# A change to a kernel

A Trainium2 kernel in raw Bass. Each change is traced through the code before it is run; then its result is given, and at the end why.

## The inputs

From the reference program:

~~~python
D_MODEL = 1024
BATCH = 1
SEQ = 256
DEPTH = 1
POOL_WIDTH = D_MODEL // 2
POOL_WINDOWS = (2, 4, 8, 16)
POOL_GROUPS = len(POOL_WINDOWS)
POOL_GC = POOL_WIDTH // POOL_GROUPS
HEAD_DIM = 64
ATTN_HEADS = (D_MODEL // 2) // HEAD_DIM
ATTN_WIDTH = ATTN_HEADS * HEAD_DIM
MOBA_BLOCK = 256
MOBA_TOPK = 3
QUERY_CHUNK = 64
ROPE_THETA = 500000.0
ROT_DIM = HEAD_DIM // 4
N_BRANCH = 2
IN_WIDTH = 2 * POOL_WIDTH + 4 * ATTN_WIDTH + N_BRANCH * D_MODEL
EPS = 1e-6
D_MIX = D_MODEL
RET_HEADS = 4
RET_DK = 128
RET_DV = 128
RET_CHUNK = 128
NSA_HEADS = 8
NSA_KV_GROUPS = 2
NSA_HPG = NSA_HEADS // NSA_KV_GROUPS
NSA_DH = 64
CMP_LEN = 32
CMP_STRIDE = 16
CMP_HID = 256
SEL_BLOCK = 64
SEL_TOPN = 16
WINDOW = 512
Q_BLOCK = 128
FORCED_SCORE = 1e9
ROPE_THETA_2 = 10000.0
PEER_HEADS = 8
PEER_NKEYS = 128
PEER_EXPERTS = PEER_NKEYS * PEER_NKEYS
PEER_TOPK = 16
PEER_DQ = 256
PEER_DHALF = PEER_DQ // 2
PEER_TOK_BLOCK = 128
NORM_EPS = 1e-6
KV_COLS = NSA_KV_GROUPS * NSA_DH
def setup_inputs(seed=0):
    out = dict(first_inputs(seed))
    for name, value in second_inputs(seed + 1).items():
        if name != "x":
            out[name + "_2"] = value
    return out
def setup_inputs(seed=0):
    import zlib
    import numpy as np
    out = dict(_drawn_inputs(seed))
    spreads = {}
    factors = {'b_ada': 8.0,
     'g_norm': 5.375,
     'pool_scale': 4.367,
     'b_ada_2': 3.038,
     'g_norm_mix_2': 7.641,
     'pe_cmp_k_2': 8.0,
     'pe_cmp_v_2': 7.079,
     'w_cmp_k1_2': 3.254,
     'b_cmp_k1_2': 8.0,
     'w_cmp_k2_2': 3.15,
     'b_cmp_v1_2': 40.959,
     'g_norm_ffn_2': 6.717,
     'g_norm_final_2': 7.839}
    for name, (base, spread) in spreads.items():
        noise = np.random.default_rng([zlib.crc32(name.encode()), seed]).standard_normal(out[name].shape)
        drawn = base * np.exp(spread * noise) if base else spread * noise
        out[name] = __import__('jax').numpy.asarray(drawn.astype(out[name].dtype))
    for name, factor in factors.items():
        out[name] = (out[name] * factor).astype(out[name].dtype)
    return out
~~~

## The kernel

This version passes the check below. Parts that the changes do not touch are left out, as marked.

~~~python
from contextlib import ExitStack
import numpy as np
import concourse.bass as bass
from concourse import mybir
F32 = mybir.dt.float32
F32R = mybir.dt.float32r
U32 = mybir.dt.uint32
ALU = mybir.AluOpType
ACT = mybir.ActivationFunctionType
AX = mybir.AxisListType.X
P = 128
T = 256
NT = T // P
D = 1024
# ... lines 15 to 17 left out
PANEL = C * 512
SLOTS = 4
H = 8
NEG = -1e30
LOWEST = -3e38
NCMP = 15
K16 = 16
# ... lines 25 to 37 stand in the diff
STREAM += [("ada1", 2, PANEL, "dve"), ("ada1", 3, PANEL, "dve"), ("ada1", 0, PANEL, "row"), ("ada1", 1, PANEL, "dve")]
STREAM += [("in1", 2, PANEL, "pe"), ("in1", 3, PANEL, "pe")]
# ... lines 40 to 50 left out
AT = {(name, i): n for n, (name, i, _, _) in enumerate(STREAM)}
ADA = [n for n, s in enumerate(STREAM) if s[3] == "dve"]
ROWS = [n for n, s in enumerate(STREAM) if s[3] == "row"]
START = 3
BLOCK_ONE = sum(n < AT["out1", 0] for n in ADA)
# ... lines 56 to 70 left out
    def high(name, i, halves=(0, 1)):
# ... lines 72 to 79 left out
    def heads(first, count, later, small={}, lag=1):
# ... lines 81 to 146 left out
    gate = ADA[-2:]
    piece = lambda k, first, last: [("sum", gate[k], c) for c in range(first, last)]
    both = lambda i: [("proj", "in2", i, t) for t in range(NT)]
# ... lines 150 to 230 left out
for k, (n, half) in enumerate(UNITS):
# ... lines 232 to 239 left out
def tables():
    f = np.float32
    tok = np.arange(T, dtype=f)
    def rope(theta, rot):
        inv = f(theta) ** (-np.arange(0, rot, 2, dtype=f) / f(rot))
        ang = (tok[:, None] * inv[None, :]).astype(f)
        both = np.stack([np.cos(ang), np.sin(ang)], 1).astype(f)
# ... lines 247 to 258 left out
    ok = (np.arange(NCMP)[None, None, :] * 16 + 31 <= (np.arange(NT)[None, :, None] * P + p[:, None, None]))
    bmask = (p[:, None] // 16 == np.arange(8)[None, :])
    sel = ((p[:, None] == np.arange(P)[None, :] % 16) & (p[:, None] < NCMP))
# ... lines 262 to 268 stand in the diff
        for t in range(T):
            lo = max(t + 1 - w, 0)
# ... lines 271 to 275 left out
    for xs in (parts, keep):
        at = 0
# ... lines 278 to 281 left out
def program(nc, d, out):
    offsets = d["offsets"]
    with ExitStack() as ctx:
# ... lines 285 to 288 left out
        sem = lambda name: ctx.enter_context(nc.semaphore(name))
        G = sb("G", P * T)
# ... lines 291 to 294 left out
        gateA, gfin, gateB = (rows[:, k * D:(k + 1) * D] for k in range(3))
        n_tab, n_keep = d["tab"].shape[1], d["keep"].shape[1]
        tab = sb("tab", n_tab + 1024)
        keep = sb("keep", n_keep)
        small = sb("small", 744)
        TMP = SLOTS * PANEL
        HALF = PANEL // 2
        over = lambda name, first, off, cols: nc.alloc_sbuf_tensor_at(name, [P, cols], F32R, offset=address[first] + 4 * off)
        gs_r = over("gs_r", "x", 0, 4 * T)
# ... lines 304 to 311 left out
        def view(tensor, off, *dims):
            n = int(np.prod(dims))
            v = tensor[:, off:off + n]
            if len(dims) == 1:
                return v
            names = "abcd"[:len(dims)]
            sizes = {names[k]: dims[k] for k in range(1, len(dims))}
# ... lines 319 to 325 stand in the diff
        ident, ones = table("ident"), table("ones")
        rope1 = table("rope1", 2, NT, 8)
        ropeR = table("ropeR", 2, NT, 64)
# ... lines 329 to 352 left out
        pbuf = [rtm(384 * k, 384) for k in range(2)] + [rows[:, 0:384]]
# ... lines 354 to 391 left out
        sq = col(4)
# ... lines 393 to 400 left out
        eq = tmp(11776, H, K16, K16)
        tv = tmp(13824, H, K16)
        tju = tmp(13952, H, K16)
# ... lines 404 to 409 stand in the diff
        w_low = [view(x, 512 * k, BATCH, P) for k in range(2)]
# ... lines 411 to 423 stand in the diff
        ps = ps[0:2] + [pair[1 + b // 2][:, (b % 2) * 512:(b % 2) * 512 + 512] for b in range(4)] + ps[2:4]
        wpair = [view(pair[1 + b], 0, BATCH, 2, P) for b in range(2)]
# ... lines 426 to 438 left out
        var_ready, rstd_ready, xn_ready = sem("var_ready"), sem("rstd_ready"), sem("xn_ready")
# ... lines 440 to 449 left out
        ret_p, ret_done, gn_var, gn_rstd = sem("ret_p"), sem("ret_done"), sem("gn_var"), sem("gn_rstd")
        sel_ready = sem("sel_ready")
# ... lines 452 to 458 stand in the diff
        up_high_ready, m_high_ready = sem("up_high_ready"), sem("m_high_ready")
        x1_high_ready, x1_low_ready = sem("x1_high_ready"), sem("x1_low_ready")
        h_high_ready, h_low_ready = sem("h_high_ready"), sem("h_low_ready")
        col_done, gelu_done = sem("col_done"), sem("gelu_done")
# ... lines 463 to 465 left out
        w_done, w_copied, z_done = sem("w_done"), sem("w_copied"), sem("z_done")
        gs_high, gs_low = sem("gs_high"), sem("gs_low")
        gate_in, gate_step, gate_full = sem("gate_in"), sem("gate_step"), sem("gate_full")
# ... lines 469 to 475 stand in the diff
            if before:
                eng.wait_ge(freed[b], before)
# ... lines 478 to 480 left out
        def bank_read(eng, s):
            b, n, _, _ = USE[s]
            eng.wait_ge(full[b], n)
# ... lines 484 to 486 left out
        def evacuated(eng, s):
            eng.wait_ge(freed[USE[s][0]], USE[s][3])
        def wait_panel(eng, n, halves=(0, 1)):
# ... lines 490 to 492 left out
        def panel_used(eng, n):
            if STREAM[n][3] == "dve":
                eng.wait_ge(acc_ready, ADA.index(n) + 1)
            elif STREAM[n][3] == "row":
                eng.wait_ge(row_full, ROWS.index(n) + 1)
            else:
                b, count, _, _ = USE[LAST_USE[n]]
                eng.wait_ge(full[b], count)
        def chained(eng, semaphore):
# ... lines 502 to 506 left out
            def link(ins):
                eng.wait_ge(semaphore, mark(ins))
            return link, mark
        i16p = ps[6][:, 0:16 * K16].rearrange("p (g k) -> p g k", g=16)
        rank_p = ps[6][:, 384:512].bitcast(U32).rearrange("p (h k) -> p h k", h=H)
# ... lines 512 to 518 stand in the diff
            at = (n % SLOTS) * PANEL
            if STREAM[n][0] in ("poolup", "attnup"):
                cols = slice(half * 512, (half + 1) * 512)
# ... lines 522 to 528 left out
        def unit_done(eng, k):
            if isinstance(UNIT_END[k], int):
                eng.wait_ge(split_part, UNIT_END[k])
# ... lines 532 to 534 left out
        def wait_low(eng, k):
            if k in POOL_UNITS:
                eng.wait_ge(split_low, 4 * (POOL_UNITS.index(k) + 1))
            else:
                eng.wait_ge(split_low_dve, DVE_UNITS.index(k) + 1)
        turned = [s for s in STEPS if s[0] == "mT"]
        def turned_high(eng, s):
            eng.wait_ge(m_high_ready, turned.index(s) + 1)
        def wq_half(h):
            n = AT[("wq", h // 2)]
            part = slice((h % 2) * HALF, (h % 2 + 1) * HALF)
            at = (n % SLOTS) * PANEL + (h % 2) * HALF
            high = view(wq_high_r, ((h + 1) % 3) * HALF, HALF)
            return n, slot[n % SLOTS][:, part], high, view(wq_low_r, at, HALF)
        def with_weights(j):
# ... lines 550 to 555 stand in the diff
        @block.sync
        def _(sp):
            sp.dma_start(c1, d["c1"]).then_inc(first_in, 16)
            loads = [(keep[:, :], d["keep"]), (c2, d["c2"]), (b1c, d["b1"]), (b2c, d["b2"]),
                     (gcol, d["g"]), (pe, d["pe"]), (cb1, d["cb1"])]
            for n, (name, i, cols, user) in enumerate(STREAM):
# ... lines 562 to 564 left out
                for half in range(2):
                    part = slice(half * (cols // 2), (half + 1) * (cols // 2))
                    sp.dma_start(slot[n % SLOTS][:, part], src[:, part]).then_inc(panel_in[n % SLOTS][half], 16)
                if n == 0:
                    sp.dma_start(xv, d["x"]).then_inc(x_in, 16)
                    for dst, src in loads:
                        sp.dma_start(dst, src).then_inc(consts_in, 16)
                if n == SLOTS:
                    sp.dma_start(tab[:, 0:n_tab], d["tab"]).then_inc(tables_in, 16)
                    sp.dma_start(gateA, d["gate1"].partition_broadcast(P)).then_inc(tables_in, 16)
                    sp.dma_start(gateB, d["gate3"].partition_broadcast(P)).then_inc(tables_in, 16)
                    sp.dma_start(gfin, d["gfin1"].partition_broadcast(P)).then_inc(tables_in, 16)
                if n == 2 * SLOTS:
                    sp.dma_start(band, d["band"]).then_inc(band_in, 16)
                    sp.dma_start(wgrp, d["wgrp"]).then_inc(band_in, 16)
                    sp.dma_start(pscale, d["pscale"].partition_broadcast(P)).then_inc(band_in, 16)
            sp.wait_ge(ring_free, 1)
            for s in range(RAW):
                sp.dma_start(raw[:, s, :], d["down"][s]).then_inc(raw_in[s], 16)
            sp.dma_start(out, xv).then_inc(x_saved, 16)
            for n in range(RAW, 2 * P):
# ... lines 586 to 594 stand in the diff
                        sp.wait_ge(w_done, NB)
                    else:
                        sp.wait_ge(gate_step, 4 * k)
                    half = slice((k % 2) * 2048, (k % 2 + 1) * 2048)
                    sp.dma_start(tab[:, 0:2048], d["ada2"][10 + k // 2][:, half]).then_inc(gate_in, 16)
            sp.wait_ge(col_done, P + 64)
# ... lines 601 to 608 stand in the diff
            sp.wait_ge(stored, 16 * 2 * NT)
        @block.gpsimd
        def _(pool):
# ... lines 612 to 614 left out
            pool.tensor_scalar(ss, ss, 1.0 / D, EPS, ALU.mult, ALU.add).then_inc(var_ready, 1)
            pool.wait_ge(var_ready, 1)
            pool.tensor_tensor(rstd, ss, half_neg[:, 0:2], ALU.pow).then_inc(rstd_ready, 1)
# ... lines 618 to 625 left out
            for t in range(NT):
                pool.wait_ge(var_ready, 2 + t)
                pool.tensor_tensor(r_pair[:, t], v_pair[:, t], half_neg[:, 0:2], ALU.pow).then_inc(rstd_ready, 1)
# ... lines 629 to 638 left out
            for u in range(43, 46):
                unit_low(u)
# ... lines 641 to 652 stand in the diff
            act.wait_ge(x_in, 16)
            for t in range(NT):
                ins = nc.scalar.activation(xn[0][:, t, :], xv[:, t, :], ACT.Square, accum_out=ss[:, t:t + 1])
            ins.then_inc(squares, 1)
            act.wait_ge(rstd_ready, 1)
            for t in range(NT):
                nc.scalar.activation(xn[0][:, t, :], xv[:, t, :], ACT.Copy, scale=rstd[:, t:t + 1]).then_inc(xn_ready, 1)
            act.wait_ge(row_full, 1)
            nc.scalar.activation(row, ps[6][0:1, :], ACT.Copy).then_inc(row_copied, 1)
            act.wait_ge(consts_in, 16 * 7)
# ... lines 663 to 669 stand in the diff
                ins.then_inc(sexp, 1)
            def x0_high_part(t, half):
                evacuated(act, ("xT", 0, t, half))
                c, tok = slice(4 * half, 4 * half + 4), slice(t * P, (t + 1) * P)
                nc.scalar.activation(x0_high[:, c, tok], hT[0][:, c, tok], ACT.Copy).then_inc(x0_high_ready, 1)
# ... lines 675 to 699 left out
            for s in STEPS:
# ... lines 701 to 704 left out
                elif kind == "xT" and s[1] > 0:
# ... lines 706 to 709 left out
                    dst, ready = (x1_high, x1_high_ready) if b == 1 else (h_high, h_high_ready)
# ... lines 711 to 799 left out
                elif kind in ("oT", "upT"):
                    src = bank_read(act, s)
                    dst = up_high[1 if kind == "oT" else 0][:, :, s[1] * P:(s[1] + 1) * P]
                    nc.scalar.activation(dst, src[:, :].rearrange("p (c n) -> p c n", c=4), ACT.Copy).then_inc(up_high_ready, 1)
                elif kind == "mT":
                    src = bank_read(act, s)
                    _, b, t, half = s
                    dst = mT_high[b][:, 4 * half:4 * half + 4, t * P:(t + 1) * P]
# ... lines 808 to 852 left out
                elif kind == "peers":
                    src = bank_read(act, s)
                    t, part = divmod(s[1], 4)
                    bank_free(nc.scalar.activation(s_all[:, t, 4 * part:4 * part + 4, :],
                                                   src[:, :].rearrange("p (g n) -> p g n", g=4), ACT.Copy), s)
                if kind == "wout":
# ... lines 859 to 862 left out
                    if b == 0:
                        act.wait_ge(xg_ready, k + 1)
                        ins = nc.scalar.activation(ps[4 + 2 * half + t][:, :], xg[:, t, c], ACT.Square, accum_out=sqg[:, t, half:half + 1])
                    ins.then_inc(squares_b, 1)
                if s == ("proj", "in2", 4, 1):
# ... lines 868 to 880 stand in the diff
                if m >= 2:
                    act.wait_ge(w_added, m - 1)
                nc.scalar.activation(w_low[m % 2], wpair[m % 2][:, :, 1, :], ACT.Copy).then_inc(w_low_copied, 1)
            def keep_weights(m):
# ... lines 885 to 887 left out
                nc.scalar.activation(Gv[:, lo:P, m * BATCH:(m + 1) * BATCH], src[:, lo:P, :], ACT.Copy).then_inc(w_copied, 1)
            nc.scalar.activation(dummy[:, 3:4], ones[:, 0:1], ACT.Gelu_apprx_tanh)
            for j in range(P):
# ... lines 891 to 893 left out
                if j == J0 - 2:
                    act.wait_ge(x_saved, 16)
                    act.wait_ge(selT_full, 1)
                    nc.scalar.activation(w_both[:, 0, :], pick[2], ACT.Copy).then_inc(picks_copied, 1)
                    nc.scalar.activation(picks, ps[4][:, :].rearrange("p (r t) -> p r t", r=2), ACT.Copy).then_inc(picks_copied, 1)
                if j == J0 - 4:
                    act.wait_ge(wexp_in, 1)
                    nc.scalar.activation(sel3[:, 2], sel3[:, 2], ACT.Exp).then_inc(wexp, 1)
# ... lines 902 to 906 left out
            act.wait_ge(w_done, NB)
            for n in range(P):
                if n >= 2:
# ... lines 910 to 922 stand in the diff
            def transposes(s, parts):
                bank = bank_to_fill(pe_, s)
                for k, src in enumerate(parts):
# ... lines 926 to 968 left out
            def products(k, outs, x_high, x_low, chunk, x_ready, thirds=(0, 1, 2)):
                _, w_high, w_low = unit_views(k)
                begins, ends = chunk == 0, UNIT_END[k] in STEPS
                if 0 in thirds:
                    pe_.wait_ge(split_high, k + 1)
                    x_ready(0)
                    for o, tok, _ in outs:
                        for c in range(4):
                            mm(o, x_high[:, chunk + c, tok], w_high[:, c, :], start=(begins and c == 0), stop=False,
                               skip_group_check=True)
# ... lines 979 to 986 left out
                for o, tok, step in outs:
                    for c in range(4):
                        ins = mm(o, x_high[:, chunk + c, tok], w_low[:, c, :], start=False, stop=(ends and c == 3),
                                 skip_group_check=True)
# ... lines 991 to 1026 left out
            for s in STEPS:
# ... lines 1028 to 1055 left out
                elif kind == "proj" and s[1] == "in1":
                    _, name, i, t = s
                    if t == 0:
                        outs = [(bank_to_fill(pe_, (*s[:3], tt)), slice(tt * P, (tt + 1) * P), (*s[:3], tt)) for tt in range(NT)]
# ... lines 1060 to 1064 left out
                elif kind in ("unit", "third"):
# ... lines 1066 to 1069 left out
                    outs = []
# ... lines 1071 to 1079 left out
                elif kind == "proj_head" or (kind == "proj" and (s[1], s[2]) in BY_ROWS):
                    _, name, i, t = s
                    step = ("proj", name, i, t)
                    n, tok, cols = AT[(name, i)], slice(t * P, (t + 1) * P), 280 if name == "in2b" else 512
# ... lines 1084 to 1109 left out
                elif kind == "score":
                    hh = s[1]
# ... lines 1112 to 1126 left out
                    else:
                        q, k = nqT[lo:lo + 64, h // 2, :], kvT[lo:lo + 64, 2 if hh < 16 else 3, h // 4, :]
                    mm(bank[:, 0:P], q[:, 0:P], k[:, 0:P], start=True, stop=True)
                    bank_full(mm(bank[:, P:3 * P], q[:, P:T], k[:, :], start=True, stop=True), s)
# ... lines 1131 to 1137 stand in the diff
                    bank_full(ins, s)
                elif kind == "pv":
                    hh = s[1]
# ... lines 1141 to 1152 left out
                    first = hh in (0, 8)
                    last = hh in (7, 23)
                    cols = slice(h * 64, (h + 1) * 64)
# ... lines 1156 to 1189 left out
                elif kind == "up":
                    _, name, t, half = s
                    if t == 0:
                        turns, place = ("upT", 0) if name == "poolup" else ("oT", 1)
                        outs = [(bank_to_fill(pe_, ("up", name, tt, half))[:, :], slice(tt * P, (tt + 1) * P), ("up", name, tt, half))
# ... lines 1195 to 1312 left out
                elif kind == "peerq":
# ... lines 1314 to 1317 left out
                    outs = [(banks[g // 2][:, (g % 2) * T:(g % 2 + 1) * T], slice(g * P, (g + 1) * P)) for g in range(4)]
                    for half in range(2):
# ... lines 1320 to 1333 left out
                        for g, (o, q) in enumerate(outs):
                            for c in range(4):
                                ins = mm(o, high[:, c, q], h_low[:, 4 * half + c, :], start=False, stop=(half == 1 and c == 3),
                                         skip_group_check=True)
# ... lines 1338 to 1341 left out
                elif kind == "peers":
                    t, part = divmod(s[1], 4)
# ... lines 1344 to 1377 left out
            for j in range(P):
                if j == J0 - 2:
                    pe_.wait_ge(sel_ready, 1)
                    for k in range(3):
                        for t in range(NT):
                            ins = nc.tensor.transpose(pick[k][:, t * P:(t + 1) * P], sel3[:, k, t, :], ident)
                    ins.then_inc(selT_full, 1)
# ... lines 1385 to 1424 stand in the diff
        @block.vector
        def _(dve):
            link, mark = chained(dve, dve_chain)
            tt, ts, stt = nc.vector.tensor_tensor, nc.vector.tensor_scalar, nc.vector.scalar_tensor_tensor
# ... lines 1429 to 1464 left out
            def ada(s):
# ... lines 1466 to 1472 left out
                part = ps[4 + k % 2][:, :] if START <= k < BLOCK_ONE else a
# ... lines 1474 to 1487 left out
            def ada_out(s):
# ... lines 1489 to 1491 left out
                part, half = divmod(i, 2)
# ... lines 1493 to 1508 left out
                else:
# ... lines 1510 to 1512 left out
                    link(ts(modA[:, blk_n, c4], modA[:, blk_n, c4], 1.0, ROOT_D if blk_n == 2 else 1.0, ALU.add, ALU.mult))
                    link(tt(modA[:, blk_n, c4], modA[:, blk_n, c4], gcol[:, blk_n, c4], ALU.mult))
# ... lines 1515 to 1522 stand in the diff
                bank_free(tt(b, src[:, 0:384], mask, ALU.add), s)
                evacuated(dve, s)
                nc.vector.tensor_reduce(mx[:, k, 0:1], b[:, 0:P], AX, ALU.max)
# ... lines 1526 to 1532 stand in the diff
                h = hh % 8
                gi = None if hh < 8 else 3 * h + (1 if hh < 16 else 2)
# ... lines 1535 to 1829 left out
            def top16(*several):
                done = [0] * len(several)
# ... lines 1832 to 1846 left out
            for t in range(NT):
# ... lines 1848 to 1852 left out
                first = vv[:, :, 0, :].unsqueeze(3).to_broadcast([P, H, K16, K16])
# ... lines 1854 to 1862 left out
                for b in range(2):
# ... lines 1864 to 1867 left out
                    link(nc.vector.tensor_reduce(sel3[:, b, t, :].rearrange("p (h k) -> p h k", h=H), eq, AX, ALU.add))
                w = sel3[:, 2, t, :].rearrange("p (h k) -> p h k", h=H)
# ... lines 1870 to 1875 stand in the diff
                link(nc.vector.tensor_reduce(sm8, w, AX, ALU.add))
# ... lines 1877 to 1882 stand in the diff
            dve.wait_ge(picks_copied, 2)
            def build(m):
# ... lines 1885 to 1903 left out
            def gate_sum(step):
# ... lines 1905 to 1910 left out
                else:
                    dve.wait_ge(gate_step, step)
                    stt(out=gate_acc[k], in0=w, scalar=scale, in1=gate_acc[k], op0=ALU.mult, op1=ALU.add).then_inc(gate_step, 1)
            def weigh_late(j):
                dve.wait_ge(gelu_done, j + 1)
                g = Gv[:, j, 0:with_weights(j)]
                tt(g, zbuf[:, 0:with_weights(j)], g, ALU.mult).then_inc(z_done, 1)
            for m in range(2):
                build(m)
            for j in range(J0, P):
                if with_weights(j):
                    weigh_late(j)
                if j in BATCH_COLUMN:
                    add_low(BATCH_COLUMN.index(j))
                if j in KEEP_COLUMN:
# ... lines 1926 to 1971 stand in the diff
    a = {k: np.asarray(v) for k, v in inputs.items()}
    tab, keep, band, offsets = tables()
# ... lines 1974 to 2015 left out
~~~

## The check

Each version is built for the chip and then run in the instruction-level simulator with its race detector on. The run must end, and the outputs must be finite and agree with the reference within bounds. A version can fail by a data race, a semaphore race, a deadlock, NaN or inf, wrong values, a read of memory that it has not written, or a refusal by the build. The simulator fills memory that was never written with NaN and refuses most reads of bytes that still belong to an earlier tile. The race detector takes semaphore waits and drains, with what follows from them, as order. Queue order serves between TensorE's matmuls and transposes, except in the row-tile case below; on another engine it does not order a compute instruction's write after an earlier compute instruction's read, whatever the distance. It also counts as data races, when nothing orders them, two engines on one PSUM bank and 32-partition quadrant, reads included; two matmuls from different row tiles of one tiling mode into one bank and quadrant; and two Pool instructions in which different Q7 cores both read or both write the same 16 partitions, the cores being counted from each operand's start partition. A wait on an engine's compute instruction covers its earlier compute instructions. Most reads of SBUF or PSUM bytes last written under another tensor's name are refused, padding included.

## Change 1, to the kernel above

~~~diff
--- before.py
+++ after.py
@@ -25,13 +25,28 @@
 RAW = 4
 SPLIT = 2
 BATCH = 4
-NB = T // BATCH
+FEW = 64
+TD = T - FEW
+REP = P // FEW
+NB = TD // BATCH
 J0 = 44
+STAGE = 8
+ROW_BUFFERS = 6
+TAKE = 8
+SUM_COLUMN = [8 + 7 * k // 4 for k in range(FEW)]
+EARLY_ROW = [100 + 2 * k for k in range(ROW_BUFFERS)]
+ROW_COLUMN = [SUM_COLUMN[k] + 1 for k in range(FEW - ROW_BUFFERS)]
+TAKE_COLUMN = [1 + k // 2 for k in range(TAKE)]
+TAKE_COLUMN += [SUM_COLUMN[TAKE * (k // TAKE - 1)] + 1 + k % TAKE for k in range(TAKE, FEW)]
+FOLD_COLUMN = 122
+LATE_ORDER = [(1, 0), (1, 1), (0, 0), (0, 1)]
 LAST_BATCH = P - 4
 GATE_LOAD = [10 + 16 * k for k in range(4)]
 GATE_SUM = [20 + 16 * k for k in range(4)]
 GATE_ROW = [48, 80]
 GATE_ADD = [54, 86]
+POOL_UP = [n for n in range(P) if n % 3 == 2]
+DVE_UP = [n for n in range(P) if n % 3 != 2]
 BATCH_COLUMN = [J0 + (LAST_BATCH - J0) * m // (NB - 1) for m in range(NB)]
 KEEP_COLUMN = BATCH_COLUMN[1:] + [LAST_BATCH + 1]
 STREAM = []
@@ -262,7 +277,8 @@
     parts = [("rope1", rope(500000.0, 16)), ("ropeR", rope(10000.0, 128)), ("ropeN", rope(10000.0, 64)),
              ("decay", decay.reshape(P, -1)), ("mask", mask), ("cmpadd", np.where(ok, 0.0, NEG).reshape(P, -1)),
              ("cmpok", ok.reshape(P, -1)), ("bmask", bmask), ("sel", sel)]
-    keep = [("ident", np.eye(P)), ("iota", np.broadcast_to(np.arange(P), (P, P))), ("ones", np.ones((P, P)))]
+    keep = [("ident", np.eye(P)), ("iota", np.broadcast_to(np.arange(P), (P, P))), ("ones", np.ones((P, P))),
+            ("lane", p[:, None] % FEW)]
     band = np.zeros((P, NT, 4, T))
     for g, w in enumerate((2, 4, 8, 16)):
         full = np.zeros((T, T))
@@ -319,7 +335,7 @@
             return v.rearrange(f"p ({' '.join(names)}) -> p {' '.join(names)}", **sizes)
         def table(name, *dims):
             at, n = offsets[name]
-            return view(keep if name in ("ident", "iota", "ones") else tab, at, *(dims or (n,)))
+            return view(keep if name in ("ident", "iota", "ones", "lane") else tab, at, *(dims or (n,)))
         slot = [view(G, k * PANEL, PANEL) for k in range(SLOTS)]
         tmp = lambda off, *dims: view(G, TMP + off, *dims)
         rtm = lambda off, *dims: view(ring, off, *dims)
@@ -404,6 +420,12 @@
         taf = tmp(14208, 2, H, K16)
         sel3 = tmp(14464, 3, NT, P)
         sm8 = tmp(15232, H)
+        stage = tmp(15360, 2, STAGE, FEW)
+        row_sum = tmp(15360, D)
+        row_buffer = [tmp(8192 + k * D, D) for k in range(ROW_BUFFERS)]
+        few = tmp(14336, D)
+        flat = view(tab, 6 * BATCH * P, P)
+        row_id, z_id, row_w, row_z = (view(tab, 6 * BATCH * P + P + FEW * k, FEW) for k in range(4))
         O1 = [view(hot_r, 512 * k, BATCH, P) for k in range(2)]
         O2 = [view(hot_r, 1024 + 1024 * k, BATCH, 2, P) for k in range(2)]
         picks = view(x, D, 2, T)
@@ -411,13 +433,16 @@
         w_both = view(w_both_r, 0, 2, T)
         gate_half = view(tab, 0, 4, 512)
         gate_acc = [view(tab, 2048 + 512 * k, 512) for k in range(2)]
-        gs = [[view(gs_r, 512 * k + 256 * part, T) for part in range(2)] for k in range(2)]
+        gs = [view(gs_r, 512 * k, 2 * TD) for k in range(2)]
         raw = view(ring, 0, RAW, D)
         wsplit = view(split_r, 0, SPLIT, 2, D)
         h_high = view(h_high_r, 0, C, T)
         h_low = view(h_low_r, 0, C, T)
         x_back, gfin2, fin = view(G, 0, NT, D), view(G, 2 * D, D), view(G, 4 * D, NT, D)
-        Gv = view(G, 0, P, T)
+        Gv = view(G, 0, P, TD)
+        z_few = nc.dram_tensor("z_few", (P, P, FEW), F32, kind="Internal").ap()
+        z_cells = z_few.rearrange("i j (f o) -> (i j f) o", o=1)
+        up_rows = d["up"].rearrange("j i d -> (j i) d")
         iota = table("iota")
         pair = [None] + [ctx.enter_context(nc.psum_tensor(f"banks{2 * b}", [P, 1024], F32)) for b in (1, 2)]
         ps = [ctx.enter_context(nc.psum_tensor(f"bank{b}", [P, 512], F32)) for b in (0, 1, 6, 7)]
@@ -452,7 +477,12 @@
         wexp, wexp_in = sem("wexp"), sem("wexp_in")
         selT_full = sem("selT_full")
         raw_in = [sem(f"raw_in{k}") for k in range(RAW)]
-        high_ready, low_ready, up_low = sem("high_ready"), sem("low_ready"), sem("up_low")
+        high_ready, low_ready = sem("high_ready"), sem("low_ready")
+        up_low_dve, up_low_pool = sem("up_low_dve"), sem("up_low_pool")
+        few_named, few_weighed, row_used = sem("few_named"), sem("few_weighed"), sem("row_used")
+        row_fetched = [sem(f"row_fetched{k}") for k in range(ROW_BUFFERS)]
+        z_stored, z_taken = ([sem(f"{name}{k}") for k in range(2)] for name in ("z_stored", "z_taken"))
+        few_moved, few_added, gate_added = sem("few_moved"), sem("few_added"), sem("gate_added")
         wq_high, wq_low, wq_done = sem("wq_high"), sem("wq_low"), sem("wq_done")
         x0_high_ready, x0_low_ready = sem("x0_high_ready"), sem("x0_low_ready")
         split_high, split_low, split_low_dve, split_part = (sem(f"split_{k}") for k in ("high", "low", "low_dve", "part"))
@@ -469,7 +499,7 @@
         sum_done, gated, y2_ready, squares2 = sem("sum_done"), sem("gated"), sem("y2_ready"), sem("squares2")
         out_ready, stored = sem("out_ready"), sem("stored")
         ring_free = sem("ring_free")
-        def row_buffer(hh):
+        def head_buffer(hh):
             return hh % 2 if hh < H else hh % 3
         def bank_to_fill(eng, s):
             b, _, before, _ = USE[s]
@@ -512,7 +542,7 @@
         best_p = ps[7][:, P:P + H]
         second_p = ps[6][:, 256:256 + H * K16].rearrange("p (h k) -> p h k", h=H)
         pick = [ps[4][:, 0:T], ps[4][:, T:2 * T], ps[5][:, 0:T]]
-        zbuf = ps[6][:, 0:T]
+        zbuf = ps[6][:, 0:TD]
         iota_p = ps[7][:, 0:P]
         def unit_views(k):
             n, half = UNITS[k]
@@ -550,6 +580,11 @@
             return BATCH * sum(column < j for column in KEEP_COLUMN)
         def late_columns(j):
             return sum(with_weights(k) > 0 for k in range(j + 1))
+        def wait_up_low(eng, n):
+            if n in POOL_UP:
+                eng.wait_ge(up_low_pool, POOL_UP.index(n) + 1)
+            else:
+                eng.wait_ge(up_low_dve, DVE_UP.index(n) + 1)
         def before_weights(m):
             return KEEP_COLUMN[m] + 1
         block = ctx.enter_context(nc.Block())
@@ -586,9 +621,13 @@
                 if n - RAW < P:
                     sp.wait_ge(low_ready, n - RAW + 1)
                 else:
-                    sp.wait_ge(up_low, n - RAW - P + 1)
+                    wait_up_low(sp, n - RAW - P)
                 src = d["down"][n] if n < P else d["up"][n - P]
                 sp.dma_start(raw[:, n % RAW, :], src).then_inc(raw_in[n % RAW], 16)
+                if RAW + STAGE - 1 <= n < P + RAW and (n - RAW + 1) % STAGE == 0:
+                    m = (n - RAW + 1) // STAGE - 1
+                    sp.wait_ge(gelu_done, STAGE * (m + 1))
+                    sp.dma_start(z_few[:, m * STAGE:(m + 1) * STAGE, :], stage[:, m % 2]).then_inc(z_stored[m % 2], 16)
                 if n - RAW - P in GATE_LOAD:
                     k = GATE_LOAD.index(n - RAW - P)
                     if k == 0:
@@ -601,8 +640,7 @@
             sp.wait_ge(x_saved, 16)
             sp.dma_start(x_back, out).then_inc(x_reloaded, 16)
             sp.dma_start(gfin2, d["gfin2"].partition_broadcast(P)).then_inc(x_reloaded, 16)
-            for k in range(2 * NT):
-                t, half = divmod(k, 2)
+            for k, (t, half) in enumerate(LATE_ORDER):
                 c = slice(half * 512, (half + 1) * 512)
                 sp.wait_ge(out_ready, k + 1)
                 sp.dma_start(out[:, t, c], fin[:, t, c]).then_inc(stored, 16)
@@ -641,12 +679,42 @@
             for t in range(NT):
                 pool.wait_ge(var_ready, 4 + t)
                 pool.tensor_tensor(rstd[:, t:t + 1], ss[:, t:t + 1], half_neg[:, 0:1], ALU.pow).then_inc(rstd_ready, 1)
+            def fetch_row(k):
+                b = k % ROW_BUFFERS
+                if k == 0:
+                    pool.wait_ge(few_named, 3 * REP)
+                    pool.wait_ge(selT_full, 1)
+                if k >= ROW_BUFFERS:
+                    pool.wait_ge(row_used, k - ROW_BUFFERS + 1)
+                pool.indirect_dma_start(row_buffer[b], None, up_rows,
+                                        bass.IndirectOffsetOnAxis(ap=row_id.bitcast(U32)[:, k:k + 1], axis=0)).then_inc(row_fetched[b], 16)
+            def take(k):
+                m = k // TAKE
+                if k == 0:
+                    for half in range(2):
+                        pool.wait_ge(z_stored[half], 16 * (P // STAGE // 2))
+                if k % TAKE == 0 and m >= 2:
+                    pool.wait_ge(few_weighed, m - 1)
+                pool.indirect_dma_start(row_z[:, k:k + 1], None, z_cells,
+                                        bass.IndirectOffsetOnAxis(ap=z_id.bitcast(U32)[:, k:k + 1], axis=0)).then_inc(z_taken[m % 2], 16)
             for j in range(P):
                 pool.wait_ge(high_ready, j + 1)
                 pool.tensor_tensor(wsplit[:, j % SPLIT, 1, :], raw[:, j % RAW, :], wsplit[:, j % SPLIT, 0, :].bitcast(F32),
                                    ALU.subtract).then_inc(low_ready, 1)
-            for t in range(NT):
-                pool.wait_ge(var_ready, 6 + t)
+                if j in EARLY_ROW:
+                    fetch_row(EARLY_ROW.index(j))
+            for n in range(P):
+                if n in POOL_UP:
+                    pool.wait_ge(high_ready, P + n + 1)
+                    pool.tensor_tensor(wsplit[:, n % SPLIT, 1, :], raw[:, n % RAW, :], wsplit[:, n % SPLIT, 0, :].bitcast(F32),
+                                       ALU.subtract).then_inc(up_low_pool, 1)
+                for k in range(FEW):
+                    if TAKE_COLUMN[k] == n:
+                        take(k)
+                if n in ROW_COLUMN:
+                    fetch_row(ROW_BUFFERS + ROW_COLUMN.index(n))
+            for k, t in enumerate((1, 0)):
+                pool.wait_ge(var_ready, 6 + k)
                 pool.tensor_tensor(rstd[:, t:t + 1], ss[:, t:t + 1], half_neg[:, 0:1], ALU.pow).then_inc(rstd_ready, 1)
         @block.scalar
         def _(act):
@@ -663,7 +731,7 @@
             nc.scalar.activation(sc2, c2, ACT.Tanh, scale=0.5).then_inc(c2_exp, 1)
             def score_exp(hh):
                 act.wait_ge(smax, hh + 1)
-                k = row_buffer(hh)
+                k = head_buffer(hh)
                 for lo, hi, part in ((0, P, 0), (P, 3 * P, 1)):
                     ins = nc.scalar.activation(pbuf[k][:, lo:hi], pbuf[k][:, lo:hi], ACT.Exp, scale=0.125,
                                                bias=nb[:, k, part:part + 1], accum_out=sm[:, k, part:part + 1])
@@ -868,13 +936,16 @@
                     act.dma_start(w2k, d["w2k"]).then_inc(w2_in, 16)
                     act.dma_start(w2v, d["w2v"]).then_inc(w2_in, 16)
             def gelu(j):
-                src, done = ps[j % 2][:, 0:T], with_weights(j)
+                src, done, m = ps[j % 2][:, 0:T], with_weights(j), j // STAGE
                 if done:
                     if with_weights(j - 1):
                         act.wait_ge(z_done, late_columns(j - 1))
-                    ins = nc.scalar.activation(zbuf[:, 0:done], src[:, 0:done], ACT.Gelu_apprx_tanh)
-                if done < T:
-                    ins = nc.scalar.activation(Gv[:, j, done:T], src[:, done:T], ACT.Gelu_apprx_tanh)
+                    nc.scalar.activation(zbuf[:, 0:done], src[:, 0:done], ACT.Gelu_apprx_tanh)
+                if done < TD:
+                    nc.scalar.activation(Gv[:, j, done:TD], src[:, done:TD], ACT.Gelu_apprx_tanh)
+                if j % STAGE == 0 and m >= 2:
+                    act.wait_ge(z_stored[m % 2], 16 * (m // 2))
+                ins = nc.scalar.activation(stage[:, m % 2, j % STAGE, :], src[:, TD:T], ACT.Gelu_apprx_tanh)
                 ins.then_inc(gelu_done, 1)
             def copy_low(m):
                 act.wait_ge(w_full, m + 1)
@@ -910,13 +981,18 @@
                     act.wait_ge(col_done, P + n - 1)
                 if late_columns(n):
                     act.wait_ge(z_done, late_columns(n))
-                nc.scalar.activation(gs[n % 2][0], Gv[:, n, :], ACT.Copy).then_inc(gs_high, 1)
+                nc.scalar.activation(gs[n % 2][:, 0:TD], Gv[:, n, :], ACT.Copy).then_inc(gs_high, 1)
                 expert_high(P + n)
-            for k in range(2 * NT):
-                t, half = divmod(k, 2)
+            act.wait_ge(few_added, 2)
+            for half in range(2):
+                c = slice(half * 512, (half + 1) * 512)
+                act.wait_ge(sum_done, half + 1)
+                nc.scalar.activation(few[0:FEW, c], ps[6 + half][FEW:P, :], ACT.Copy).then_inc(few_moved, 1)
+            for k, (t, half) in enumerate(LATE_ORDER):
                 c = slice(half * 512, (half + 1) * 512)
                 act.wait_ge(y2_ready, k + 1)
-                nc.scalar.activation(fin[:, t, c], x_back[:, t, c], ACT.Square, accum_out=sq[:, k:k + 1]).then_inc(squares2, 1)
+                nc.scalar.activation(fin[:, t, c], x_back[:, t, c], ACT.Square, accum_out=sq[:, 2 * t + half:2 * t + half + 1])\
+                    .then_inc(squares2, 1)
         @block.tensor
         def _(pe_):
             mm = nc.tensor.matmul
@@ -1131,7 +1207,7 @@
                 elif kind == "pT":
                     hh = s[1]
                     pe_.wait_ge(snorm, hh + 1)
-                    p_ = pbuf[row_buffer(hh)]
+                    p_ = pbuf[head_buffer(hh)]
                     bank = bank_to_fill(pe_, s)
                     for k in range(3):
                         ins = nc.tensor.transpose(bank[:, k * P:(k + 1) * P], p_[:, k * P:(k + 1) * P], ident)
@@ -1385,40 +1461,48 @@
                 down(j)
                 if j in BATCH_COLUMN:
                     weights(BATCH_COLUMN.index(j))
+            def up_parts(n):
+                g, w = gs[n % 2], wsplit[:, n % SPLIT]
+                first, both, first_low = g[:, 0:P], g[:, P:2 * P], g[:, 2 * P:3 * P]
+                halves = [(half, slice(half * 512, (half + 1) * 512)) for half in range(2)]
+                return first, both, first_low, w, halves
             def up(n):
-                outs = [(ps[4 + 2 * t + half][:, :], slice(t * P, (t + 1) * P), slice(half * 512, (half + 1) * 512))
-                        for t in range(NT) for half in range(2)]
-                g, w = gs[n % 2], wsplit[:, n % SPLIT]
+                first, both, first_low, w, halves = up_parts(n)
                 pe_.wait_ge(gs_high, n + 1)
                 pe_.wait_ge(high_ready, P + n + 1)
-                for k, (o, tok, cols) in enumerate(outs):
-                    if n == 0 and k == 2:
-                        pe_.wait_ge(z_done, late_columns(P - 1))
-                    mm(o, g[0][:, tok], w[:, 0, cols], start=(n == 0), stop=False, skip_group_check=True)
-                pe_.wait_ge(gs_low, n + 1)
-                for o, tok, cols in outs:
-                    mm(o, g[1][:, tok], w[:, 0, cols], start=False, stop=False, skip_group_check=True)
-                pe_.wait_ge(up_low, n + 1)
-                for o, tok, cols in outs:
-                    ins = mm(o, g[0][:, tok], w[:, 1, cols], start=False, stop=False, skip_group_check=True)
+                for half, cols in halves:
+                    mm(ps[4 + half][:, :], first, w[:, 0, cols], start=(n == 0), stop=False, skip_group_check=True)
+                if n == 0:
+                    pe_.wait_ge(z_done, late_columns(P - 1))
+                pe_.wait_ge(gs_low, 2 * n + 1)
+                for half, cols in halves:
+                    mm(ps[6 + half][:, :], both, w[:, 0, cols], start=(n == 0), stop=False, skip_group_check=True)
+                pe_.wait_ge(gs_low, 2 * n + 2)
+                for half, cols in halves:
+                    mm(ps[4 + half][:, :], first_low, w[:, 0, cols], start=False, stop=False, skip_group_check=True)
+                wait_up_low(pe_, n)
+                for half, cols in halves:
+                    mm(ps[4 + half][:, :], first, w[:, 1, cols], start=False, stop=False, skip_group_check=True)
+                for half, cols in halves:
+                    ins = mm(ps[6 + half][:, :], both, w[:, 1, cols], start=False, stop=False, skip_group_check=True)
                 ins.then_inc(col_done, 1)
                 if n in GATE_ROW:
                     k = GATE_ROW.index(n)
                     pe_.wait_ge(gate_step, 8 * (k + 1))
                     mm(ps[k][:, :], ones, gate_acc[k], start=True, stop=True).then_inc(gate_full, 1)
             def last_up(n):
-                g, w = gs[n % 2], wsplit[:, n % SPLIT]
+                first, both, first_low, w, halves = up_parts(n)
                 pe_.wait_ge(gs_high, n + 1)
                 pe_.wait_ge(high_ready, P + n + 1)
-                pe_.wait_ge(gs_low, n + 1)
-                pe_.wait_ge(up_low, n + 1)
-                for t in range(NT):
-                    tok = slice(t * P, (t + 1) * P)
-                    for half in range(2):
-                        o, cols = ps[4 + 2 * t + half][:, :], slice(half * 512, (half + 1) * 512)
-                        mm(o, g[0][:, tok], w[:, 0, cols], start=False, stop=False, skip_group_check=True)
-                        mm(o, g[1][:, tok], w[:, 0, cols], start=False, stop=False, skip_group_check=True)
-                        mm(o, g[0][:, tok], w[:, 1, cols], start=False, stop=True, skip_group_check=True).then_inc(sum_done, 1)
+                pe_.wait_ge(gs_low, 2 * n + 2)
+                wait_up_low(pe_, n)
+                for half, cols in halves:
+                    mm(ps[6 + half][:, :], both, w[:, 0, cols], start=False, stop=False, skip_group_check=True)
+                    mm(ps[6 + half][:, :], both, w[:, 1, cols], start=False, stop=True, skip_group_check=True).then_inc(sum_done, 1)
+                for half, cols in halves:
+                    mm(ps[4 + half][:, :], first, w[:, 0, cols], start=False, stop=False, skip_group_check=True)
+                    mm(ps[4 + half][:, :], first_low, w[:, 0, cols], start=False, stop=False, skip_group_check=True)
+                    mm(ps[4 + half][:, :], first, w[:, 1, cols], start=False, stop=True, skip_group_check=True).then_inc(sum_done, 1)
             for n in range(P - 1):
                 up(n)
             last_up(P - 1)
@@ -1515,8 +1599,8 @@
             def head_mask(hh):
                 s = ("score", hh)
                 src = bank_read(dve, s)
-                k = row_buffer(hh)
-                used = [e for e in range(hh) if row_buffer(e) == k]
+                k = head_buffer(hh)
+                used = [e for e in range(hh) if head_buffer(e) == k]
                 if used:
                     dve.wait_ge(full[USE[("pT", used[-1])][0]], USE[("pT", used[-1])][1])
                 b = pbuf[k]
@@ -1526,7 +1610,7 @@
                 link(nc.vector.tensor_reduce(mx[:, k, 1:2], b[:, P:3 * P], AX, ALU.max))
                 ts(nb[:, k, :], mx[:, k, :], -0.125, None, ALU.mult).then_inc(smax, 1)
             def head_norm(hh):
-                k = row_buffer(hh)
+                k = head_buffer(hh)
                 dve.wait_ge(sexp, hh + 1)
                 link(nc.vector.reciprocal(rs[:, k, :], sm[:, k, :]))
                 b = pbuf[k]
@@ -1870,6 +1954,16 @@
                 link(nc.vector.tensor_copy(best_p, tv[:, :, 0]))
                 link(tt(w, tv, best_p.unsqueeze(2).to_broadcast([P, H, K16]), ALU.subtract))
             dve.sem_inc(wexp_in, 1)
+            def name_few(dst, src):
+                for r in range(REP):
+                    ins = nc.vector.tensor_copy(dst[r * FEW:(r + 1) * FEW, :], src[TD - P:P, r * FEW:(r + 1) * FEW])
+                    ins.then_inc(few_named, 1)
+            link(stt(out=flat, in0=sel3[:, 1, 1, :], scalar=float(P), in1=sel3[:, 0, 1, :], op0=ALU.mult, op1=ALU.add))
+            name_few(row_id.bitcast(U32), flat)
+            dve.wait_ge(few_named, REP)
+            link(ts(flat, sel3[:, 0, 1, :], float(P * FEW), table("lane"), ALU.mult, ALU.add))
+            link(stt(out=flat, in0=sel3[:, 1, 1, :], scalar=float(FEW), in1=flat, op0=ALU.mult, op1=ALU.add))
+            name_few(z_id.bitcast(U32), flat)
             dve.wait_ge(wexp, 1)
             for t in range(NT):
                 w = sel3[:, 2, t, :].rearrange("p (h k) -> p h k", h=H)
@@ -1877,6 +1971,7 @@
                 link(nc.vector.reciprocal(best_p, sm8))
                 link(tt(w, w, best_p.unsqueeze(2).to_broadcast([P, H, K16]), ALU.mult))
             dve.sem_inc(sel_ready, 1)
+            name_few(row_w, sel3[:, 2, 1, :])
             dve.wait_ge(selT_full, 1)
             dve.wait_ge(picks_copied, 1)
             link(tt(w_both[:, 1, :], pick[2], w_both[:, 0, :].bitcast(F32), ALU.subtract))
@@ -1926,46 +2021,81 @@
                     weigh(KEEP_COLUMN.index(j))
                 if j in BATCH_COLUMN and BATCH_COLUMN.index(j) + 2 < NB:
                     build(BATCH_COLUMN.index(j) + 2)
+            def add_row(k):
+                b, m = k % ROW_BUFFERS, k // TAKE
+                if k % TAKE == 0:
+                    part = slice(k, k + TAKE)
+                    dve.wait_ge(z_taken[m % 2], 16 * TAKE * (m // 2 + 1))
+                    dve.wait_ge(few_named, 3 * REP)
+                    tt(row_w[:, part], row_w[:, part], row_z[:, part], ALU.mult).then_inc(few_weighed, 1)
+                    dve.wait_ge(few_weighed, m + 1)
+                dve.wait_ge(row_fetched[b], 16 * (k // ROW_BUFFERS + 1))
+                if k == 0:
+                    ins = ts(row_sum, row_buffer[b], row_w[:, 0:1], None, ALU.mult)
+                else:
+                    dve.wait_ge(row_used, k)
+                    ins = stt(out=row_sum, in0=row_buffer[b], scalar=row_w[:, k:k + 1], in1=row_sum, op0=ALU.mult, op1=ALU.add)
+                ins.then_inc(row_used, 1)
             for n in range(P):
+                g = gs[n % 2]
                 dve.wait_ge(gs_high, n + 1)
-                tt(gs[n % 2][1], Gv[:, n, :], gs[n % 2][0].bitcast(F32), ALU.subtract).then_inc(gs_low, 1)
-                dve.wait_ge(high_ready, P + n + 1)
-                tt(wsplit[:, n % SPLIT, 1, :], raw[:, n % RAW, :], wsplit[:, n % SPLIT, 0, :].bitcast(F32), ALU.subtract)\
-                    .then_inc(up_low, 1)
+                tt(g[:, TD:2 * P], Gv[:, n, P:TD], g[:, P:TD].bitcast(F32), ALU.subtract).then_inc(gs_low, 1)
+                tt(g[:, 2 * P:3 * P], Gv[:, n, 0:P], g[:, 0:P].bitcast(F32), ALU.subtract).then_inc(gs_low, 1)
+                if n in DVE_UP:
+                    dve.wait_ge(high_ready, P + n + 1)
+                    tt(wsplit[:, n % SPLIT, 1, :], raw[:, n % RAW, :], wsplit[:, n % SPLIT, 0, :].bitcast(F32), ALU.subtract)\
+                        .then_inc(up_low_dve, 1)
                 for k in range(4):
                     if GATE_SUM[k] <= n < GATE_SUM[k] + 4:
                         gate_sum(4 * k + n - GATE_SUM[k])
                 if n in GATE_ADD:
                     k = GATE_ADD.index(n)
                     dve.wait_ge(gate_full, k + 1)
-                    g = gateB[:, k * 512:(k + 1) * 512]
-                    link(tt(g, ps[k][:, :], g, ALU.add))
+                    gate = gateB[:, k * 512:(k + 1) * 512]
+                    tt(gate, ps[k][:, :], gate, ALU.add).then_inc(gate_added, 1)
+                if n in SUM_COLUMN:
+                    add_row(SUM_COLUMN.index(n))
+                if n == FOLD_COLUMN:
+                    dve.wait_ge(row_used, FEW)
+                    nc.vector.tensor_copy(few[FEW:P, :], row_sum[0:FEW, :]).then_inc(few_added, 1)
+                if n == FOLD_COLUMN + 2:
+                    dve.wait_ge(few_added, 1)
+                    tt(few[FEW:P, :], few[FEW:P, :], row_sum[FEW:P, :], ALU.add).then_inc(few_added, 1)
             dve.wait_ge(x_reloaded, 32)
             link(ts(gfin2, gfin2, ROOT_D, None, ALU.mult))
+            dve.wait_ge(gate_added, 2)
+            dve.wait_ge(few_added, 2)
             def add_sum(k):
-                t, half = divmod(k, 2)
+                t, half = LATE_ORDER[k]
                 c = slice(half * 512, (half + 1) * 512)
                 dve.wait_ge(sum_done, k + 1)
-                tt(fin[:, t, c], ps[4 + k][:, :], gateB[:, c], ALU.mult).then_inc(gated, 1)
+                if t == 1:
+                    dve.wait_ge(few_moved, half + 1)
+                    tt(few[0:FEW, c], ps[6 + half][0:FEW, :], few[0:FEW, c], ALU.add).then_inc(few_added, 1)
+                    dve.wait_ge(few_added, half + 3)
+                    src = few[:, c]
+                else:
+                    src = ps[4 + half][:, :]
+                tt(fin[:, t, c], src, gateB[:, c], ALU.mult).then_inc(gated, 1)
                 dve.wait_ge(gated, k + 1)
                 tt(x_back[:, t, c], x_back[:, t, c], fin[:, t, c], ALU.add).then_inc(y2_ready, 1)
-            def variance(t):
-                dve.wait_ge(squares2, 2 * t + 2)
+            def variance(k, t):
+                dve.wait_ge(squares2, 2 * k + 2)
                 ts(ss[:, t:t + 1], sq[:, 2 * t:2 * t + 1], sq[:, 2 * t + 1:2 * t + 2], D * EPS, ALU.add, ALU.add).then_inc(var_ready, 1)
-            def final(t, half):
+            def final(k, t, half):
                 c = slice(half * 512, (half + 1) * 512)
-                dve.wait_ge(rstd_ready, 6 + t)
+                dve.wait_ge(rstd_ready, 6 + k)
                 stt(out=fin[:, t, c], in0=x_back[:, t, c], scalar=rstd[:, t:t + 1], in1=gfin2[:, c], op0=ALU.mult, op1=ALU.mult)\
                     .then_inc(out_ready, 1)
             for k in range(3):
                 add_sum(k)
-            variance(0)
+            variance(0, 1)
             add_sum(3)
-            final(0, 0)
-            variance(1)
-            final(0, 1)
+            final(0, 1, 0)
+            variance(1, 0)
+            final(0, 1, 1)
             for half in range(2):
-                final(1, half)
+                final(1, 0, half)
 def kernel(**inputs):
     import concourse.bacc as bacc
     from concourse.bass_utils import run_bass_kernel_spmd
~~~

### Trace

1. The diff, in order.
   - Constants: FEW=64, TD=192, NB=48, and column schedules for rows, takes and sums.
   - `lane` is added to `keep`.
   - New G views: `stage`, `row_sum`, `row_buffer`, `few`. New tab views: `flat`, `row_id`, `z_id`, `row_w`, `row_z`.
   - `gs` becomes 384 columns, `Gv` becomes 192 wide, and DRAM `z_few` is new.
   - `up_low` is split in two, and new semaphores are added. `row_buffer(hh)` becomes `head_buffer`.
   - SP stores `stage` and follows LATE_ORDER.
   - Pool gains indirect fetches and a third of the up splits.
   - ACT writes `stage`, a narrower `gs`, and `few[0:64]`.
   - PE packs `both` into banks 6 and 7.
   - DVE names the slots, adds rows, folds them and reorders the tail.

2. Space in G. TMP is 4*4096=16384 and G has 32768 columns. `Gv` takes 128*192=24576. `row_buffer` k starts at 24576+1024k and ends at 30720. `few` is 30720..31744. `stage` (1024 columns) and `row_sum` share 31744..32768, exactly the end. Does `row_sum` overwrite unsent stage data? Its first write follows `z_taken[0]` at 128. Pool issues those takes only after both `z_stored` reach 128, so all stores have landed.

3. `few` overlaps `sel3` (30848..31616). The first `few` write is at n=122. PE's reads of `sel3` are closed by the DVE `wait_ge(selT_full, 1)`, and ACT's Exp by `wexp`. `row_buffer[5]` overlaps `tv` and part of `taf`. Pool waits for `few_named` 6, which DVE raises after those temporaries, and `high_ready` covers ACT's earlier reads.

4. Tab views: 3072..3456, above `gate_acc` (2048..3072) and `gate_half`. The O1 and O2 sizes total 3072 columns. The printed widths besides decay sum to 996, and the decay width and the `hot_r` placement are in left-out lines. No printed line contradicts the fit.

5. Stores. The condition gives n=11,19,...,131, m=0..15. At n=11 SP has issued raw 0..11 and waits for `gelu_done` 8, which needs only raw 0..9. At n=131 it waits for 128, also reachable. `gelu(16)` waits for `z_stored[0]` 16, store 0. Store 2 needs `gelu_done` 24, so it follows that wait and cannot feed it. For m=15, ACT waits on `z_stored[1]` at 112: stores 1,3,...,13. The counts agree.

6. Addresses. `up_rows` is (j i), and `flat` is sel1*128+sel0. `z_few` is [i,j,f], flattened i*8192+j*64+f. `flat` becomes sel0*8192+lane, then adds sel1*64. Is the lane right? The source partitions 64..127 hold tokens 192..255 and p%64 is 0..63. `stage` holds tokens 192..255 in that order. The largest value is 1048575, below 2^24. `name_few` copies partitions 64..127 to 0..63 for slots 0..63 and to 64..127 for slots 64..127, a whole 128 slots. `name_few` reads `flat` before it is rewritten; `few_named` REP closes that hazard. The other `flat` steps are linked.

7. Takes. Columns for k=0..7 are 1,1,2,2,3,3,4,4, and the sum begins at n=8. k=8..15 run at 9..16 for SUM_COLUMN[8]=22. k=16 is at 23 and waits for `few_weighed` 1, raised after DVE's wait on `z_taken[0]`=128, so batch 2 cannot satisfy batch 0's wait. The last batch runs at 93..100, is needed at 106, and waits for `few_weighed` 6. DVE waits for 128*(7//2+1)=512 on `z_taken[1]`, four batches of eight. It closes.

8. Fetches. Rows 0..5 go at j=100..110. Row 6 goes at n=9 and waits for `row_used` 1, which DVE raises at n=8. Row 63 goes at SUM_COLUMN[57]+1=108 and waits for 58. The last sum is at 118. `row_fetched[b]` has one DMA in flight, since each refill waits for its use. The Trainium skill's DMA page warns that two DMAs in flight on one semaphore blur an intermediate count; the takes share a semaphore, but DVE waits for the full batch total.

9. Is there a cycle between Pool and DVE? Pool at n=9 needs DVE's n=8. That needs `gs_high` 9, ACT's column 8, which waits for `col_done` P+7, PE's column 6. Pool's split of n=8 precedes its column 9. SP's raw load waits for the split four columns back. Nothing points forwards. Pool's first take needs store 15, issued by SP at n=131 before raw 132. No cycle.

10. `wsplit` and raw. The low write at n waits for `high_ready` P+n+1, and ACT printed `col_done` P+n-1 before that column, hence PE's n-2 is finished. SP's refill waits through `wait_up_low` on the proper engine: n%3==2 is Pool, 42 columns, the others DVE, 86.

11. Matmuls. ACT fills g 0..191, DVE g 192..255 (lows of tokens 128..191) and 256..383 (lows of tokens 0..127). `gs_low` is 2n+1, then 2n+2, in DVE's order. `both` gives high-part rows 0..63 and low-part rows 64..127, against both weight parts. Banks 4 and 5 receive high*high, low*high and high*low. Banks 6 and 7 wait for the last `z_done` before the first start=True. Does the earlier start in bank 4 hit a reader of `wpair`? `gs_high` 1 follows `wait_ge(w_done, NB)` and ACT's own copies. It closes.

12. Down phase with 192. BATCH_COLUMN runs 44..124 over 48 distinct values and the last KEEP_COLUMN is 125, so `with_weights(126)`=192 and the empty `Gv` slice is skipped by `if done < TD`. `gelu_done` sits on the stage instruction and covers the earlier ones.

13. Tail. `few[64:128]` is written at n=122 and 124 (`few_added` 1, 2). ACT copies banks 6 and 7, partitions 64..127, after `sum_done` 1 and 2, raising `few_moved`. DVE reads partitions 0..63 only after `few_moved`, so no shared bank access in time. PE is by then in banks 4 and 5. The sum raises `few_added` 3, then 4, matching half+3. `sum_done` order, LATE_ORDER, `squares2` 2k+2, `var_ready` 6+k, `rstd_ready` 6+k and `out_ready` all run t=1, then t=0, and `sq` is indexed by t. `gate_added` 2 is awaited before gateB is read.

14. `x_back`, `gfin2` and `fin` need G 0..6144, `Gv` columns 0..31; `col_done` P+64 covers these.

15. Legality. Pool operands are SBUF. The indirect DMAs are on Pool, which the Trainium skill's DMA page assigns to indirect patterns. Each DVE instruction of the fold reads both SBUF inputs from partition 64, and the t=1 sum has one PSUM input. Eighteen semaphores are added net of `up_low`; the total cannot be formed.

16. No fault is met. The riskiest new access is `row_sum` over `stage`, closed by `pool.wait_ge(z_stored[half], 16 * (P // STAGE // 2))` with DVE's `z_taken` wait. What remains is the hidden placement of earlier temporaries. The forecast is a pass.

Verdict before the run: it passes the check (chance of passing: 77 in 100).

### Result

The version passed the check. It also gave the right result on a Trainium2 chip.

## Why change 1 passed

A near version deadlocked:

~~~text
DeadlockException: Deadlock detected!
simulate(): machine quiescent with 24 timeline(s) still parked — deadlock:
  core 0 I-1067: parked on SemWait { wait: SyncWait { sync_type: semaphore, id: 175, ant_name: Some("high_ready"), wait_mode: sem_ge_imm, wait_value: Some(20), wait_reg: None }, receive_overhead_ns: 35 }
  core 0 I-14294: parked on SemWait { wait: SyncWait { sync_type: semaphore, id: 168, ant_name: Some("wexp"), wait_mode: sem_ge_imm, wait_value: Some(1), wait_reg: None }, receive_overhead_ns: 7 }
[cut]
~~~

From that version to this one:

~~~diff
--- before.py
+++ after.py
@@ -625,6 +625,6 @@
                 src = d["down"][n] if n < P else d["up"][n - P]
                 sp.dma_start(raw[:, n % RAW, :], src).then_inc(raw_in[n % RAW], 16)
-                if n % STAGE == (RAW - 1) % STAGE and RAW + STAGE <= n < P + RAW:
-                    m = (n - RAW) // STAGE
+                if RAW + STAGE - 1 <= n < P + RAW and (n - RAW + 1) % STAGE == 0:
+                    m = (n - RAW + 1) // STAGE - 1
                     sp.wait_ge(gelu_done, STAGE * (m + 1))
                     sp.dma_start(z_few[:, m * STAGE:(m + 1) * STAGE, :], stage[:, m % 2]).then_inc(z_stored[m % 2], 16)
~~~

The riskiest place is the stage ring: two halves of eight columns, emptied by SP and refilled by ACT. At column 16, ACT's `act.wait_ge(z_stored[m % 2], 16 * (m // 2))` requires 16 on `z_stored[0]`, so store 0 must be issued without needing column 16.

The line that keeps this right is `if RAW + STAGE - 1 <= n < P + RAW and (n - RAW + 1) % STAGE == 0:`. It fires at n = 11, 19, ..., 131 with m = 0..15, and store 0 needs only `gelu_done` 8.

The near version began at `RAW + STAGE <= n`, which is 12. It skipped n = 11, so its first store was m = 1 at n = 19. The first increment of `z_stored[0]` was store 2 at n = 27, behind `gelu_done` 24. ACT stops in `gelu(16)`, when `gelu_done` can have reached only 16: a cycle.

The message fits. The wait for `high_ready` 20 is met by ACT's high split of row 19, which likely stands behind `gelu(16)`. The `wexp` wait needs ACT at `j == J0 - 4`, column 40. The printed lines do not name ACT's or SP's own parked instruction. The rule, a wait whose only increment depends on the waiter, comes from the code and the message.

The trace in hindsight. The forecast was right. Step 5 decided it: 16 stores, m = 0..15, with store 0 independent of `gelu(16)`.

Step 13 is false in "PE is by then in banks 4 and 5": at `sum_done` 1, when ACT may copy bank 6, PE may still be in bank 7. Step 15 is false in "Each DVE instruction of the fold reads both SBUF inputs from partition 64": the first is a `tensor_copy` with one input, from partition 0. Its "Eighteen semaphores are added net of `up_low`" is also false: 18 are new, 17 net.

Step 4 rested on the unprinted decay width and `hot_r` placement, and step 15 left the semaphore total open; the pass settles that both fit.

To carry over. When a staging ring is drained by stores issued inside another loop, run the firing condition by hand for the first and last trip. Check that the store index starts at 0 and that each store can be issued before the refill that waits for it.
